# A change to a kernel

A Trainium2 kernel in Tile. Each change is traced through the code before it is run; then its result is given, and at the end why.

## The inputs

From the reference program:

~~~python
D_MODEL = 2048
BATCH = 1
SEQ = 256
DEPTH = 1
DEC_BATCH = 8
DEC_SEQ = 8
PAST_LEN = 2048
PAGE_SIZE = 128
MIX_WIDTH = D_MODEL
LRU_WIDTH = MIX_WIDTH // 2
LRU_BLOCKS = 8
LRU_BLOCK = LRU_WIDTH // LRU_BLOCKS
CONV_WIDTH = 4
LRU_C = 8.0
RWKV_WIDTH = MIX_WIDTH - LRU_WIDTH
RWKV_HEAD = 64
RWKV_HEADS = RWKV_WIDTH // RWKV_HEAD
DECAY_LORA = 64
A_LORA = 64
G_LORA = 160
SHIFT_WIDTH = 3 * RWKV_WIDTH + DECAY_LORA + A_LORA + G_LORA
P_TOTAL = 2 * LRU_WIDTH + SHIFT_WIDTH
RWKV_SPLITS = [RWKV_WIDTH, 2 * RWKV_WIDTH, 3 * RWKV_WIDTH,
               3 * RWKV_WIDTH + DECAY_LORA, 3 * RWKV_WIDTH + DECAY_LORA + A_LORA]
DECAY_SCALE = math.exp(-0.5)
N_MEM = 256
X_HEADS = 4
X_HEAD_DIM = D_MODEL // X_HEADS
D_FF = 4 * D_MODEL
LN_EPS = 1e-5
GN_EPS = 64e-5
ALPHA = (2 * DEPTH) ** 0.25
BETA = (8 * DEPTH) ** -0.25
kernel_name = "hymba_rglru_rwkv7_memxattn_step"
~~~

The reference program's inputs, by name, type and shape:

~~~text
x_prompt: float32 [1, 256, 2048]
x_sample: float32 [8, 8, 2048]
mem_prompt: float32 [1, 256, 2048]
cache_mem_k: float32 [1, 8, 256, 4, 512]
cache_mem_v: float32 [1, 8, 256, 4, 512]
state_lru_h: float32 [1, 8, 1024]
state_lru_conv: float32 [1, 8, 3, 1024]
state_rwkv_S: float32 [1, 8, 16, 64, 64]
state_rwkv_shift: float32 [1, 8, 3360]
w_in: float32 [1, 2048, 5408]
lru_conv_w: float32 [1, 4, 1024]
lru_conv_b: float32 [1, 1024]
lru_wa: float32 [1, 8, 128, 128]
lru_ba: float32 [1, 1024]
lru_wx: float32 [1, 8, 128, 128]
lru_bx: float32 [1, 1024]
lru_L: float32 [1, 1024]
rwkv_mu: float32 [1, 3360]
rwkv_w0: float32 [1, 1024]
rwkv_w_up: float32 [1, 64, 1024]
rwkv_a0: float32 [1, 1024]
rwkv_a_up: float32 [1, 64, 1024]
rwkv_g_up: float32 [1, 160, 1024]
rwkv_k_k: float32 [1, 1024]
rwkv_k_a: float32 [1, 1024]
rwkv_r_k: float32 [1, 16, 64]
rwkv_ln_w: float32 [1, 1024]
rwkv_ln_b: float32 [1, 1024]
w_out: float32 [1, 2048, 2048]
ln1_g: float32 [1, 2048]
ln1_b: float32 [1, 2048]
xa_wq: float32 [1, 2048, 2048]
xa_wk: float32 [1, 2048, 2048]
xa_wv: float32 [1, 2048, 2048]
xa_wo: float32 [1, 2048, 2048]
ln2_g: float32 [1, 2048]
ln2_b: float32 [1, 2048]
mlp_w1: float32 [1, 2048, 8192]
mlp_w2: float32 [1, 8192, 2048]
ln3_g: float32 [1, 2048]
ln3_b: float32 [1, 2048]
~~~

## The kernel

This version passes the check below. Parts that the changes do not touch are left out, as marked.

~~~python
import math
from contextlib import ExitStack
import numpy as np
import concourse.bass as bass
import concourse.tile as tile
from concourse import mybir
F32 = mybir.dt.float32
F32R = mybir.dt.float32r
AF = mybir.ActivationFunctionType
ALU = mybir.AluOpType
AX = mybir.AxisListType
PSUM = bass.MemoryType.PSUM
DRAM = bass.MemoryType.DRAM
D = 2048
NTOK = 320
NP = 256
# ... lines 17 to 20 left out
DECAY = math.exp(-0.5)
# ... lines 22 to 26 left out
WIN_TILES = []
# ... lines 28 to 30 left out
def _groups(n, first):
    g, m = [], 0
    while m < n:
        s = first if m == 0 else 1
        g.append((m, s))
        m += s
    return g
G_IN = _groups(len(WIN_TILES) - 2, 4) + [(len(WIN_TILES) - 2, 2)]
G_SQ = _groups(16, 4)
G_V = [(0, 4), (4, 4), (8, 4), (12, 4)]
# ... lines 41 to 50 stand in the diff
    p = np.arange(128)
    c[:, C_BO:C_BO + 128] = (p[:, None] // 64 == p[None, :] // 64)
    c[:, C_ONE:C_ONE + 128] = 1.0
    t = np.arange(64)
    low = (t[:, None] > t[None, :]).astype(np.float32)
    same = (t[:, None] // 8 == t[None, :] // 8).astype(np.float32)
    up, upi = low.T, low.T + np.eye(64, dtype=np.float32)
# ... lines 58 to 65 stand in the diff
for _name, _w in (("mu", 27), ("w0", 8), ("a0", 8), ("kk", 8), ("ka", 8), ("rk", 8), ("lnw", 8), ("lnb", 8),
                  ("cw0", 8), ("cw1", 8), ("cw2", 8), ("cw3", 8), ("cb", 8), ("ba", 8), ("bx", 8), ("lam", 8),
                  ("g1", 16), ("b1", 16), ("g2", 16), ("b2", 16), ("g3", 16), ("b3", 16),
                  ("h0", 64), ("sh", 216), ("cv", 192)):
    VEC[_name] = _n
    _n += _w
# ... lines 72 to 94 stand in the diff
        n = 1
        for d in out.shape[1:]:
            n *= d
# ... lines 98 to 115 stand in the diff
        end = max(self.free[e], t) + c
        self.free[e] = end
        if self.cur is not None:
            self.cur.t = end + 0.1
    def pick(self, n, costs):
        t = self.clock if self.cur is None else max(self.clock, self.cur.t)
        return min(costs, key=lambda e: max(self.free[e], t) + costs[e][0] + costs[e][1] * n)
    def dma(self, t=2.5):
        if self.cur is not None:
            self.cur.t = max(self.clock, self.cur.t) + t
    def add(self, gen, name=None, after=0.0, eng=None):
        self.tasks.append(Task(gen, name, self.clock + after, eng is None, eng))
    def run(self, gen, name=None):
        task = Task(gen, name, self.clock)
        self.tasks.append(task)
        self.step(task)
# ... lines 132 to 134 left out
        prev, self.cur = self.cur, task
# ... lines 136 to 144 left out
        self.cur = prev
# ... lines 146 to 172 left out
PE = "PE"
# ... lines 174 to 177 left out
        eng, e, sch = self._x
# ... lines 179 to 184 left out
class Stream:
    def __init__(self, nc, sch, A, tt, raw, hp, lp, srcs, ahead_load, ahead_conv):
        self.nc, self.sch, self.A, self.tt = nc, sch, A, tt
# ... lines 188 to 193 left out
        sch.poll = self.poll
# ... lines 195 to 214 left out
        cur, self.sch.cur = self.sch.cur, None
        self.A.copy(h, t)
        self.sch.cur = cur
# ... lines 218 to 220 left out
    def get(self, i):
        while self.n_load < min(len(self.srcs), i + 1 + self.al):
            self.load()
        while self.n_conv < min(self.n_load, i + 1 + min(i, self.ac)):
            self.conv()
        self.poll(i)
        return self.c.pop(i)
def body(ctx, tc, I, O):
    nc = tc.nc
    ctx.enter_context(tc.manual_schedule())
    sch = Sched()
    V, A, G, T = (Eng(e, n, sch) for e, n in ((nc.vector, "V"), (nc.scalar, "A"), (nc.gpsimd, "G"), (nc.tensor, "T")))
    mult, add, sub, mx = ALU.mult, ALU.add, ALU.subtract, ALU.max
    def cols(ap):
        n = 1
# ... lines 236 to 248 stand in the diff
    rawp = ctx.enter_context(tc.tile_pool(name="wraw", bufs=4))
    hp = ctx.enter_context(tc.tile_pool(name="wh", bufs=3))
    lp = ctx.enter_context(tc.tile_pool(name="wl", bufs=3))
    psp = ctx.enter_context(tc.tile_pool(name="ps", bufs=8, space=PSUM))
# ... lines 253 to 267 stand in the diff
        return E[:, DER[name] + i:DER[name] + i + w]
    sh_out = cst.tile([128, 27, 9], F32, name="sh_out")
    cv_out = cst.tile([128, 8, 9, 3], F32, name="cv_out")
    h_out = cst.tile([128, 8, 9], F32, name="h_out")
    srcs = []
    base = {}
    def reg(key, name, i0, n):
        base[key] = len(srcs)
        srcs.extend(I[name][i0 + i] for i in range(n))
# ... lines 277 to 288 left out
    def mm_piece(i, p, g, act, N, ps, after=None):
# ... lines 290 to 304 left out
    def mm_group(first, g, act, N, after=None):
        ps = [ax() for _ in range(g)]
# ... lines 307 to 318 left out
    class Act:
# ... lines 320 to 344 left out
        def put(self, kt, raw):
            h, l = self(kt)
            A.copy(h, raw)
            tt(l, raw, h.bitcast(F32), sub)
# ... lines 349 to 352 left out
    def derive():
        V.tensor_scalar(der("w0h", 0, 8), vec("w0", 0, 8), 0.5, None, op0=mult)
# ... lines 355 to 366 stand in the diff
        A.activation(t0, lam, AF.Abs)
        A.activation(t0, t0, AF.Exp, scale=-1.0)
        yield
        V.tensor_scalar(t1, t0, 2.0, None, op0=add)
        V.reciprocal(t1, t1)
        V.tensor_mul(t0, t0, t1)
        V.tensor_mul(t1, t0, t0)
        V.memset(t2, 1.0 / 17.0)
        for k in range(7, -1, -1):
            V.tensor_mul(t2, t2, t1)
            V.tensor_scalar(t2, t2, 1.0 / (2 * k + 1), None, op0=add)
            if k % 2:
                yield
        V.tensor_mul(t2, t2, t0)
        V.tensor_scalar(t3, lam, -1.0, 0.0, op0=mult, op1=mx)
        V.scalar_tensor_tensor(t3, t2, 2.0, t3, op0=mult, op1=add)
        V.tensor_scalar(der("sp8", 0, 8), t3, LRU_C, None, op0=mult)
        V.tensor_scalar(der("nsp8", 0, 8), t3, -LRU_C, None, op0=mult)
    mk = drp.tile([16, 128, NP], F32, name="mk")
    mv = drp.tile([128, 2, D], F32, name="mv")
    with ExitStack() as mx_ctx:
        tp = mx_ctx.enter_context(tc.tile_pool(name="tmp", bufs=NTMP))
# ... lines 389 to 396 stand in the diff
            nc.sync.dma_start(t, I["x"][kt // 2][:, kt % 2, :])
            if kt % 2 and st.n_load < 4:
# ... lines 399 to 412 stand in the diff
        for kt in range(1, 4):
# ... lines 414 to 420 stand in the diff
        bx = [drp.tile([45 * MS], F32, name=f"bx{i}") for i in range(2)]
        for i in range(2):
            nc.gpsimd.dma_start(bx[i][0:40960].rearrange("(p n) -> p n", p=128), d1)
            nc.gpsimd.dma_start(bx[i][40960:40960 + 5760].rearrange("(p n) -> p n", p=128), d1[:, :45])
        def blocks(t, h):
# ... lines 426 to 466 stand in the diff
            return ap.rearrange("p a s -> p (a s)")
        def loras(p):
            LW[p] = p2.tile([128, 128], F32, name="lw")
# ... lines 470 to 485 stand in the diff
            lw = LW.pop(p)
            k2 = tmp()
            A.activation(k2, zk, AF.Square, scale=vec("kk", p))
            pw, pa = ax(), ax()
# ... lines 490 to 547 stand in the diff
                             MU[:, 0:1].to_broadcast([128, 4, 2, 64]))
            sch.cur.t -= 1.0
# ... lines 550 to 560 stand in the diff
                V.tensor_mul(GM[:, i, 4], p4[i][:, 0:128].rearrange("p (a t) -> p a t", a=2), MU[:, 1])
            inv = {}
            sch.add(invert(p, GM, inv), ("inv", p), 0.5)
# ... lines 564 to 572 stand in the diff
            BT = p2.tile([128, 4, 128], F32, name="BT")
# ... lines 574 to 580 stand in the diff
            pv = ax()
            for c in range(4):
                for h in HS:
                    mm(pv[h, c * 64:c * 64 + 64], zv[h, c * 64:c * 64 + 64], ident[h, h])
            yield
            for i, h in enumerate(HS):
                copy(UV[h, :, i, :], pv[h, :256].rearrange("p (c i) -> p c i", c=4))
            bk_used.add(p)
            lg = p2.tile([128, 2, 128], F32, name="lg")
            nc.sync.dma_start(lg, I["lora"][p, :, 1:3])
            S0 = p2.tile([128, 8, 64], F32, name="S0")
            nc.sync.dma_start(S0, I["S0"][p])
            while "XT" not in inv:
                yield 1.0
            XT = inv["XT"]
            smp = {}
            sch.add(sample(p, S0, AR, XT, GM, B4, UV4, PT, smp), ("smp", p))
            yield PE
            po = ax()
# ... lines 600 to 615 stand in the diff
                for i, o in enumerate(HS[::-1]):
                    copy(UV[o, c, i, :], pr[o, 64:128])
                yield PE
                for i, h in enumerate(HS):
                    mm(pr[h, 128:192], BT[:, c, 64 * i:64 * i + 64], UV[:, c, i, :])
                Sn = p2.tile([128, 64], F32, name="S")
                if c:
# ... lines 623 to 633 stand in the diff
            o = tmp()
            A.copy(o[:, :NP], po[:, :NP])
# ... lines 636 to 665 stand in the diff
            yield
            for h in range(2):
                nc.sync.dma_start(blocks(bm[b], h), GM[HS[1 - h], h, :, 0, :])
            sch.dma()
            Mp = p1.tile([40, 16, 16], F32, name="Mp")
            Xp = p1.tile([40, 16, 16], F32, name="Xp")
            tt = p1.tile([40, 64], F32, name="tt")
            yield
# ... lines 674 to 692 stand in the diff
            sch.dma()
            yield
            Xn = p1.tile([128, 5, 64], F32, name="Xn")
            for h in range(2):
                nc.sync.dma_start(Xn[HS[1 - h]], blocks(bx[b], h))
            sch.dma()
            XT = p2.tile([128, 5, 64], F32, name="XT")
            yield
            V.transpose(XT.rearrange("p c s -> p (c s)"), Xn.rearrange("p c s -> p (c s)"))
            yield PE
            Q = [slice(32 * g, 32 * g + 32) for g in range(4)]
# ... lines 704 to 724 stand in the diff
            for c in range(5):
                for g in (0, 2):
                    mm(pz[Q[g + 1], c * 32:c * 32 + 32], GM[Q[g], 1 - g // 2, c, 0, 32:64], Xn[Q[g], c, 0:32])
            Z = p1.tile([128, 5, 32], F32, name="Z")
            for g in (1, 3):
                copy(Z[Q[g]], pz[Q[g], 0:160].rearrange("p (c s) -> p c s", c=5))
            yield PE
            px = ax()
            for c in range(5):
                for g in (0, 2):
                    mm(px[Q[g], c * 32:c * 32 + 32], Z[Q[g + 1], c, :], XT[Q[g + 1], c, 32:64])
# ... lines 736 to 739 left out
            res["XT"] = XT
        def sample(p, S0, AR, XT, GM, B4, UV, PT, res):
            RO = p1.tile([128, 2, 64], F32, name="RO")
            ro = ax()
            for b in range(8):
                for h in HS:
                    mm(ro[h, b * 16:b * 16 + 16], S0[h, b, :], AR[h, 4, :, b * 8:b * 8 + 8])
            yield
            copy(RO.rearrange("p a (b t) -> p a b t", t=8),
                 ro[:, 0:128].rearrange("p (b a t) -> p a b t", a=2, t=8))
            yield PE
# ... lines 751 to 756 stand in the diff
            yield PE
            for o in HS:
                mm(pr[o, 64:128], XT[o, 4, :], R[o, :])
            for i, o in enumerate(HS[::-1]):
                copy(UV[o, i], pr[o, 64:128])
            yield
            um = [p1.tile([128, 8, 64], F32, name=f"um{i}") for i in range(2)]
            for i in range(2):
                tt(um[i], UV[:, i:i + 1, :].to_broadcast([128, 8, 64]),
                                BM.unsqueeze(2).to_broadcast([128, 8, 64]), mult)
            sch.cur.t -= 2.0
# ... lines 768 to 776 stand in the diff
            pu = ax()
            for i, h in enumerate(HS):
                mm(pu[h, :], B4[:, i, :], um[i].rearrange("p b i -> p (b i)"))
# ... lines 780 to 782 left out
            tt(S0, S0, PT[:, 4:12].unsqueeze(2).to_broadcast([128, 8, 64]), mult)
            nc.gpsimd.dma_start(O["Ss"][p], S0)
        lru = {}
        def lru_load(i):
            if i < 8:
                lru["w", i] = p2.tile([128, 2, 128], F32, name="lruw")
                nc.sync.dma_start(lru["w", i], I["lru_w"][i])
        def lru_task(i, ue):
            lw = lru.pop(("w", i))
# ... lines 792 to 798 stand in the diff
            xc = tmp()
# ... lines 800 to 820 stand in the diff
            A.activation(ta, r, AF.Tanh, scale=der("sp8", i))
            A.activation(r, a, AF.Square)
# ... lines 823 to 829 stand in the diff
            r0 = r[:, NP:NTOK].rearrange("p (b t) -> p b t", t=8)[:, :, 0]
            t8 = p1.tile([128, 8], F32, name="t8")
            tt(t8, a0, vec("h0", 8 * i, 8), mult)
            tt(r0, r0, t8, add)
            G.memset(a0, 0.0)
# ... lines 835 to 842 stand in the diff
            q = r
# ... lines 844 to 853 stand in the diff
        z = {}
        def on_win(m, ps):
            kind, i = WIN_TILES[m]
            if m == 4:
                sch.drain("der")
            if kind == "c":
# ... lines 860 to 871 stand in the diff
                    sch.add(rwkv(i, z.pop(("r", i)), z.pop(("k", i)), z.pop(("v", i))), ("rwkv", i), 2.0)
# ... lines 873 to 879 stand in the diff
                G.memset(ue[:, 0:3], 0.0)
                G.tensor_copy(us[:, :, 0:3], vec("cv", 24 * i, 24).rearrange("p (b t) -> p b t", t=3))
                sch.drain(("lru", i - 1))
                sch.add(lru_task(i, ue), ("lru", i), 1.0)
            else:
                u = tmp()
                A.copy(u, ps[:, :NTOK])
                lru["u", i] = u
        lru_load(0)
        def mem_prod(kt):
            t = tmp(NP)
            nc.sync.dma_start(t, I["mem"][kt // 4][:, kt % 4, :])
            Mm.put(kt, t)
        Mm = Act(U[0:8], NP, prod=mem_prod)
        linear("w_in", G_IN, X, NTOK, on_win, lambda kt: Mm.need(kt) if kt % 4 == 3 and kt < 15 else None)
        def on_k(m, ps):
            t = tmp(NP)
            A.copy(t, ps[:, :NP])
            nc.gpsimd.dma_start(mk[m], t)
# ... lines 899 to 904 stand in the diff
        nc.gpsimd.dma_start(O["shift"], sh_out)
        nc.gpsimd.dma_start(O["conv"], cv_out)
        nc.gpsimd.dma_start(O["lru_h"], h_out)
    def v_group(g, first, pool):
        ps = [ax() for _ in range(2)]
        for p in range(8):
            h, l = st.get(first + p)
# ... lines 912 to 921 left out
            t = pool.tile([128, 2, 256], F32, name=("pr", "prs", "prT", "prTs")[2 * (g % 2) + m])
# ... lines 923 to 926 left out
    class Norm:
        def __init__(self, pool, gname, bname, dt):
# ... lines 929 to 931 left out
            self.cb = pool.tile([128, NTOK], F32, name="cb", bufs=1)
# ... lines 933 to 1032 left out
    RU = [lambda n, i=i: rp.tile([128, 4, n], F32R, tag=f"r{i}", name=f"r{i}") for i in range(8)]
    with ExitStack() as c:
        wp = c.enter_context(tc.tile_pool(name="n1", bufs=2, reuse_waits="tile"))
        sp = c.enter_context(tc.tile_pool(name="soft", bufs=1, reuse_waits="tile"))
# ... lines 1037 to 1119 left out
        def attend_prompt(h, q):
# ... lines 1121 to 1140 left out
            pr = sp.tile([128, 2, 256], F32, name="pr")
# ... lines 1142 to 1149 left out
            pt = ax()
# ... lines 1151 to 1158 left out
            prL = sp.tile([128, 2, 256], F32R, name="pr")
            V.tensor_sub(prL, pt.rearrange("p (m t) -> p m t", m=2), prT.bitcast(F32))
            yield PE
            for d2 in range(2):
                pa = ax()
# ... lines 1164 to 1177 left out
        def attend_sample(h, q):
# ... lines 1179 to 1189 left out
            pr = sp.tile([128, 2, 256], F32, name="prs")
            yield from softmax(ps, pr, "mxs")
            yield PE
            pt = ax()
# ... lines 1194 to 1201 left out
            for g2 in range(2):
                pa = ax()
# ... lines 1204 to 1212 left out
                pt = ax()
# ... lines 1214 to 1260 left out
        ps = [ax() for _ in range(6)]
# ... lines 1262 to 1269 left out
        for _ in n2.finish():
            pass
        X2 = Act(RU)
# ... lines 1273 to 1311 left out
        for _ in n3.finish():
# ... lines 1313 to 1323 left out
def _layout(a):
# ... lines 1325 to 1332 left out
    codes = np.zeros((D, 384), f)
    codes[:, :288] = w[:, base + 3072:]
    tiles = {"x": 0, "g": 1024, "r": base, "k": base + 1024, "v": base + 2048}
    cols = [codes[:, i * 128:i * 128 + 128] if k == "c" else w[:, tiles[k] + i * 128:tiles[k] + i * 128 + 128]
# ... lines 1337 to 1357 left out
    cv = a["cache_mem_v"][0].reshape(8, 2, 128, 4, 512)
    r["cache_v"] = cv.transpose(3, 0, 2, 1, 4)
    mu = np.zeros((27 * 128,), f)
    mu[:3360] = a["rwkv_mu"][0]
    sh = np.zeros((8, 27 * 128), f)
# ... lines 1363 to 1383 left out
def _unlayout(o):
# ... lines 1385 to 1390 left out
    cv = o["conv"].transpose(2, 3, 1, 0).reshape(9, 3, 1024)
    Sp = o["Sp"].reshape(16, 64, 64).transpose(0, 2, 1).reshape(1, 1, 16, 64, 64)
    Ss = o["Ss"].reshape(16, 64, 8, 64).transpose(2, 0, 3, 1).reshape(1, 8, 16, 64, 64)
    sh = o["shift"].transpose(2, 1, 0).reshape(9, 27 * 128)[:, :3360]
    out = (yp, ys, mk, mv, h[None, :1], cv[None, :1], Sp, sh[None, :1], h[None, 1:], cv[None, 1:], Ss, sh[None, 1:])
    return tuple(np.ascontiguousarray(x, dtype=np.float32) for x in out)
def kernel(**inputs):
# ... lines 1398 to 1401 left out
    I = {k: nc.dram_tensor("in_" + k, x.shape, mybir.dt.from_np(x.dtype), kind="ExternalInput").ap()
# ... lines 1403 to 1408 left out
~~~

## The check

Each version is built for the chip and then run in the instruction-level simulator with its race detector on. The run must end, and the outputs must be finite and agree with the reference within bounds. A version can fail by a data race, a semaphore race, a deadlock, NaN or inf, wrong values, a read of memory that it has not written, or a refusal by the build. The simulator fills memory that was never written with NaN and refuses most reads of bytes that still belong to an earlier tile. Tile gives a tile its slot at its first write; tiles of one tag take their slots in the order in which the code first writes them, while other ready work may be reordered; a deadlock over slots is found when the kernel is built.

## Change 1, to the kernel above

~~~diff
--- before.py
+++ after.py
@@ -41,10 +41,12 @@
 G_1 = _groups(16, 1)
 G_WK = _groups(16, 2)
 G_WO = [(0, 4), (4, 2)] + [(m, 1) for m in range(6, 16)]
-C_ID, C_BO, C_ONE, C_SEL, C_MU = 0, 128, 256, 384, 384 + 320
+C_ID, C_ONE, C_SEL, C_BO = 0, 128, 256, 256 + 512
+C_MU = C_BO + 128
 C_BM = C_MU + 256
-C_MB = C_BM + 8
-C_N = C_MB + 64
+C_CEN = C_BM + 8
+C_ODD = C_CEN + 128
+C_N = C_ODD + 1
 def _const_block():
     c = np.zeros((128, C_N), np.float32)
     c[:, C_ID:C_ID + 128] = np.eye(128)
@@ -58,8 +60,11 @@
     mu = np.stack([np.stack([up, upi], 1), np.stack([up * same, upi * same], 1)], 1)
     c[:, C_MU:C_MU + 256] = np.tile(mu.reshape(64, 256), (2, 1))
     c[:, C_BM:C_BM + 8] = (p[:, None] % 64 // 8 == np.arange(8)[None, :])
-    off = (t[:, None] // 32 == t[None, :] // 32) & (t[:, None] // 16 < t[None, :] // 16)
-    c[:, C_MB:C_MB + 64] = np.tile(off, (2, 1))
+    for j in range(4):
+        c[32 * j, C_SEL + 128 * j:C_SEL + 128 * j + 64] = 1.0
+        c[32 * j + 16, C_SEL + 128 * j + 64:C_SEL + 128 * j + 128] = 1.0
+    c[:, C_CEN:C_CEN + 128] = np.eye(128) - c[:, C_BO:C_BO + 128] / 64
+    c[:, C_ODD] = p % 32 >= 16
     return c
 VEC = {}
 _n = 0
@@ -72,23 +77,25 @@
 NVEC = _n
 DER = {}
 _n = 0
-for _name, _w in (("w0h", 8), ("a0h", 8), ("ka2", 8), ("ka1", 8), ("nba", 8), ("bxh", 8), ("sp8", 8), ("nsp8", 8),
-                  ("t0", 8), ("t1", 8), ("t2", 8), ("t3", 8), ("eps", 1), ("geps", 1), ("mdec", 1), ("pdec", 1)):
+for _name, _w in (("w0h", 8), ("a0h", 8), ("ka2", 8), ("ka1", 8), ("kkh", 8), ("sp8", 8), ("nsp8", 8),
+                  ("t0", 8), ("t1", 8), ("t2", 8), ("t3", 8), ("eps", 1), ("geps", 1), ("mdec", 1)):
     DER[_name] = _n
     _n += _w
 NDER = _n
-NTMP = 20
+NTMP = 18
 NPB = 3
 MARGIN = 0.3
 QUEUE = 1.2
 NKV = 8
 TB = 80
+TABLE = {AF.Exp: (0,), AF.Tanh: (0, 2), AF.Sigmoid: (2,), AF.Sqrt: (3,)}
 class Sched:
     def __init__(self):
         self.clock = 0.0
         self.free = {"V": 0.0, "A": 0.0, "G": 0.0}
         self.tasks = []
         self.cur = None
+        self.table = 0
         self.poll = lambda: None
     def account(self, e, op, a, k):
         out = a[0] if a else k["out"]
@@ -98,18 +105,24 @@
         if e == "T":
             m = a[1].shape[-1]
             if a[1].dtype == F32R:
-                c = max(n / 2400.0, 0.107)
+                c = (n + 32) / 2400.0
             else:
-                c = max(m / 128 * 0.214, 4 * n / 2400.0)
-                c *= 0.3 if m <= 32 else 0.75 if m <= 64 else 1.0
+                c = max(m / 128 * 0.107, 4 * n / 2400.0)
+                c *= 0.3 if m <= 32 else 0.55 if m <= 64 else 1.0
             self.clock += c
             if self.cur is not None:
                 self.cur.t = max(self.cur.t, self.clock + 0.2)
             return
         if e == "V":
-            c = 0.06 + 5.5e-3 * n if op == "reciprocal" else 0.12 + 1.06e-3 * n
+            c = (0.06 + 6.5e-3 * n if op == "reciprocal" else 0.12 + 2.3e-3 * n if op == "tensor_tensor_scan" else
+                 0.15 + 1.05e-3 * n)
         elif e == "A":
-            c = 0.22 + 0.75e-3 * n
+            c = 0.2 + 0.85e-3 * n
+            f = TABLE.get(a[2]) if op == "activation" else None
+            if f is not None:
+                if self.table not in f:
+                    self.table = f[0]
+                    c += 1.3
         else:
             c = 0.15 + 2.1e-3 * n
         t = self.clock if self.cur is None else max(self.clock, self.cur.t)
@@ -236,13 +249,14 @@
         for d in ap.shape[1:]:
             n *= d
         return n
+    pool_wait = [6.0]
     def copy(out, in_):
-        if sch.pick(cols(out), {"V": (0.12, 1.06e-3), "A": (0.22, 0.75e-3)}) == "V":
+        if sch.pick(cols(out), {"V": (0.15, 1.05e-3), "A": (0.2, 0.85e-3)}) == "V":
             V.tensor_copy(out, in_)
         else:
             A.copy(out, in_)
     def tt(out, a, b, op):
-        e = sch.pick(cols(out), {"V": (0.12, 1.06e-3), "G": (0.15, 2.1e-3)})
+        e = sch.pick(cols(out), {"V": (0.15, 1.05e-3), "G": (0.15 + pool_wait[0], 2.3e-3)})
         (V if e == "V" else G).tensor_tensor(out, a, b, op=op)
     cst = ctx.enter_context(tc.tile_pool(name="cst", bufs=1))
     up = ctx.enter_context(tc.tile_pool(name="units", bufs=1))
@@ -253,15 +267,11 @@
     drp = ctx.enter_context(tc.tile_pool(name="dr", bufs=1, space=DRAM))
     def ax():
         return psp.tile([128, 512], F32, name="ps")
-    K = cst.tile([128, C_N], F32, name="K")
+    K = cst.tile([128, C_BO], F32, name="K")
     W = cst.tile([128, NVEC], F32, name="W")
     E = cst.tile([128, NDER], F32, name="E")
     ident = K[:, C_ID:C_ID + 128]
-    bones = K[:, C_BO:C_BO + 128]
     ones = K[:, C_ONE:C_ONE + 128]
-    MU = K[:, C_MU:C_MU + 256].rearrange("p (c a t) -> p c a t", c=2, a=2)
-    BM = K[:, C_BM:C_BM + 8]
-    MB = K[:, C_MB:C_MB + 64]
     def vec(name, i, w=1):
         return W[:, VEC[name] + i:VEC[name] + i + w]
     def der(name, i=0, w=1):
@@ -355,12 +365,10 @@
         V.tensor_scalar(der("a0h", 0, 8), vec("a0", 0, 8), 0.5, None, op0=mult)
         V.tensor_scalar(der("ka2", 0, 8), vec("ka", 0, 8), 0.5, None, op0=mult)
         V.tensor_scalar(der("ka1", 0, 8), vec("ka", 0, 8), -0.5, 1.0, op0=mult, op1=add)
-        V.tensor_scalar(der("nba", 0, 8), vec("ba", 0, 8), -1.0, None, op0=mult)
-        V.tensor_scalar(der("bxh", 0, 8), vec("bx", 0, 8), 0.5, None, op0=mult)
+        V.tensor_scalar(der("kkh", 0, 8), vec("kk", 0, 8), -0.5, None, op0=mult)
         V.memset(der("eps"), LN_EPS)
         V.memset(der("geps"), GN_EPS)
         V.memset(der("mdec"), -0.5 * DECAY)
-        V.memset(der("pdec"), 0.5 * DECAY)
         yield
         lam = vec("lam", 0, 8)
         t0, t1, t2, t3 = (der(f"t{i}", 0, 8) for i in range(4))
@@ -389,8 +397,20 @@
         pp = mx_ctx.enter_context(tc.tile_pool(name="pair", bufs=NPB))
         p2 = mx_ctx.enter_context(tc.tile_pool(name="pair2", bufs=2))
         p1 = mx_ctx.enter_context(tc.tile_pool(name="one", bufs=1))
+        KM = p1.tile([128, C_N - C_BO], F32, name="KM")
+        def km_(c, n):
+            return KM[:, c - C_BO:c - C_BO + n]
+        bones, CEN, BM, ODD = km_(C_BO, 128), km_(C_CEN, 128), km_(C_BM, 8), km_(C_ODD, 1)
+        MU = km_(C_MU, 256).rearrange("p (c a t) -> p c a t", c=2, a=2)
+        omu = p1.tile([128, 27], F32, name="omu")
+        shm = p1.tile([128, 27, 8], F32, name="shm")
+        def derive0():
+            mu = vec("mu", 0, 27)
+            V.tensor_scalar(omu, mu, -1.0, 1.0, op0=mult, op1=add)
+            V.tensor_tensor(shm, vec("sh", 0, 216).rearrange("p (j b) -> p j b", b=8),
+                            mu.unsqueeze(2).to_broadcast([128, 27, 8]), op=mult)
         def tmp(n=NTOK):
-            return tp.tile([128, 352], F32, name="t")[:, :n]
+            return tp.tile([128, 356], F32, name="t")[:, :n]
         xr = {}
         def x_tile(kt):
             xr[kt] = t = tmp()
@@ -399,14 +419,15 @@
                 st.load()
             if kt == 7:
                 nc.sync.dma_start(W, I["vecs"])
-                nc.sync.dma_start(K, I["cst"])
+                nc.sync.dma_start(K, I["cst"][:, 0:C_BO])
+                nc.sync.dma_start(KM, I["cst"][:, C_BO:C_N])
         def x_prod(kt):
             while len(xr) < min(kt + 4, KT):
                 x_tile(len(xr))
             X.put(kt, xr[kt])
             if kt == 12:
+                derive0()
                 sch.add(derive(), "der", 1.0)
-                G.tensor_copy(bones_r, bones)
         X = Act(U[0:8], prod=x_prod)
         x_tile(0)
         st.load()
@@ -414,7 +435,9 @@
             x_tile(kt)
         code = p1.tile([128, NTOK], F32, name="code")
         sg = p1.tile([128, 2, NTOK], F32, name="sg")
+        d0 = p1.tile([128, NTOK], F32, name="d0")
         d1 = p1.tile([128, NTOK], F32, name="d1")
+        nc.gpsimd.memset(d0, 0.0)
         nc.gpsimd.memset(d1, 0.0)
         MS = 64 * 16 + 16
         bm = [drp.tile([45 * MS], F32, name=f"bm{i}") for i in range(2)]
@@ -426,41 +449,27 @@
             return bass.AP(tensor=t.tensor, offset=t.offset + 4 * h * MS, ap=[[64, 64], [8 * MS, 5], [1, 64]])
         def diag(t):
             return bass.AP(tensor=t.tensor, offset=t.offset, ap=[[MS, 40], [64, 16], [1, 16]])
+        def seqs(ap):
+            return ap[:, NP:NTOK].rearrange("p (b t) -> p b t", t=8)
         def shifted(j, ps, out):
-            ue = tmp(329)
-            us = ue[:, 257:329].rearrange("p (b t) -> p b t", t=9)
-            A.copy(ue[:, 1:257], ps[:, :NP])
-            A.copy(us[:, :, 1:9], ps[:, NP:NTOK].rearrange("p (b t) -> p b t", t=8))
-            V.memset(ue[:, 0:1], 0.0)
-            V.tensor_copy(us[:, :, 0:1], vec("sh", 8 * j, 8).unsqueeze(2))
-            dd = tmp(329)
-            tt(dd[:, 0:328], ue[:, 0:328], ue[:, 1:329], sub)
-            G.tensor_copy(sh_out[:, j, 0:1], ue[:, 256:257])
-            G.tensor_copy(sh_out[:, j, 1:9], us[:, :, 8:9].rearrange("p b o -> p (b o)"))
-            yield
-            V.scalar_tensor_tensor(out[:, :NP], dd[:, :NP], vec("mu", j), ue[:, 1:257], op0=mult, op1=add)
-            V.scalar_tensor_tensor(out[:, NP:NTOK].rearrange("p (b t) -> p b t", t=8),
-                                   dd[:, 257:329].rearrange("p (b t) -> p b t", t=9)[:, :, 0:8],
-                                   vec("mu", j), us[:, :, 1:9], op0=mult, op1=add)
+            A.activation(out, ps[:, :NTOK], AF.Identity, scale=omu[:, j:j + 1])
+            A.copy(sh_out[:, j, :], ps[:, 255:NTOK:8])
+            V.scalar_tensor_tensor(out[:, 1:NP], ps[:, 0:NP - 1], vec("mu", j), out[:, 1:NP], op0=mult, op1=add)
+            V.scalar_tensor_tensor(seqs(out)[:, :, 1:8], seqs(ps)[:, :, 0:7], vec("mu", j), seqs(out)[:, :, 1:8],
+                                   op0=mult, op1=add)
+            V.tensor_add(out[:, NP:NTOK:8], out[:, NP:NTOK:8], shm[:, j, :])
         def codes(i, ps):
             z = tmp()
-            yield from shifted(24 + i, ps, z)
+            shifted(24 + i, ps, z)
             yield
             if i == 0:
                 A.activation(code[0:64], z[0:64], AF.Tanh)
                 A.copy(code[64:128], z[64:128])
             else:
-                o = sg[:, i - 1, :]
-                A.activation(o, z, AF.Tanh, scale=0.5)
-                yield
-                V.tensor_scalar(o, o, 0.5, 0.5, op0=mult, op1=add)
-        def starts(ap):
-            return [ap[:, 0:NP].rearrange("p (c t) -> p c t", t=64)[:, :, 0],
-                    ap[:, NP:NTOK].rearrange("p (b t) -> p b t", t=8)[:, :, 0]]
+                A.activation(sg[:, i - 1, :], z, AF.Sigmoid)
         def c5(ap):
             return ap.rearrange("p (c t) -> p c t", t=64)
         HS = (slice(0, 64), slice(64, 128))
-        bones_r = p1.tile([128, 128], F32R, name="bones_r")
         LW = {}
         bk_used = set()
         def both(ap):
@@ -470,16 +479,16 @@
             nc.sync.dma_start(LW[p], I["lora"][p, :, 0])
         def mm(o, a, b, start=True, stop=True):
             T.matmul(o, a, b, start=start, stop=stop, skip_group_check=True)
-        def halves(x):
-            hl = [tp.tile([128, 352], F32R, name="t")[:, :NTOK] for _ in range(2)]
-            A.copy(hl[0], x)
-            tt(hl[1], x, hl[0].bitcast(F32), sub)
-            return hl
-        def head_sums(hl):
+        def head_sums(x):
             ps = ax()
-            T.matmul(ps[:, :NTOK], bones_r, hl[0], start=True, stop=False)
-            T.matmul(ps[:, :NTOK], bones_r, hl[1], start=False, stop=True)
-            return ps
+            for j in range(4):
+                mm(ps[32 * j:32 * j + 32, 0:TB], bones[:, 48:80], x[:, TB * j:TB * j + TB])
+            return ps[:, 0:TB]
+        def head_spread(x):
+            ps = ax()
+            for j in range(4):
+                mm(ps[:, TB * j:TB * j + TB], K[:, C_SEL + 128 * j:C_SEL + 128 * j + 128], x)
+            return ps[:, :NTOK]
         def rwkv(p, zr, zk, zv):
             while sch.alive("codes"):
                 yield 0.5
@@ -490,58 +499,59 @@
             T.matmul(pw[:, :NTOK], lw[0:64, :], code[0:64, :], start=True, stop=True)
             T.matmul(pa[:, :NTOK], lw[64:128, :], code[64:128, :], start=True, stop=True)
             yield
-            th, w, wi = tmp(), tmp(), tmp()
+            th, ta = tmp(), tmp()
+            X2 = p1.tile([128, 2, NTOK], F32, name="X2")
             A.activation(th, pw[:, :NTOK], AF.Tanh, scale=0.5, bias=der("w0h", p))
-            A.activation(w, th, AF.Exp, scale=-0.5 * DECAY, bias=der("mdec"))
-            A.activation(wi, th, AF.Exp, scale=0.5 * DECAY, bias=der("pdec"))
-            ta, km = th, tmp()
             A.activation(ta, pa[:, :NTOK], AF.Tanh, scale=0.5, bias=der("a0h", p))
-            A.activation(km, ta, AF.Identity, scale=der("ka2", p), bias=der("ka1", p))
-            for a, b in zip(starts(d1), starts(w)):
-                G.tensor_copy(a, b)
-                G.memset(b, 0.0)
-            yield PE
-            pn = ax()
-            T.matmul(pn[:, :NTOK], bones, k2, start=True, stop=True)
-            yield
-            G.tensor_scalar(ta, ta, -0.5, -0.5, op0=mult, op1=add)
-            V.tensor_mul(km, zk, km)
-            rk = tmp()
-            V.scalar_tensor_tensor(rk, zr, vec("rk", p), km, op0=mult, op1=mult)
-            kk = k2
-            V.tensor_scalar(kk, pn[:, :NTOK], 1e-24, None, op0=mx)
+            A.activation(X2[:, 0], ta, AF.Identity, scale=der("ka2", p), bias=der("ka1", p))
+            yield PE
+            pn = head_sums(k2)
+            for d, t0, t1 in ((d0, 1, None), (d1, 0, 1)):
+                for v, n in ((c5, NP), (seqs, NTOK)):
+                    A.activation(v(d[:, :n])[:, :, t0:t1], v(th[:, :n])[:, :, t0:t1], AF.Exp, scale=-0.5 * DECAY,
+                                 bias=der("mdec"))
+            yield
+            qn = p1.tile([128, TB], F32, name="qn")
+            V.tensor_scalar(qn, pn, 1e-24, None, op0=mx)
+            V.tensor_mul(X2[:, 0], zk, X2[:, 0])
+            A.activation(qn, qn, AF.Sqrt)
+            rk = th
+            V.scalar_tensor_tensor(rk, zr, vec("rk", p), X2[:, 0], op0=mult, op1=mult)
+            P = tmp(1 + NTOK)
+            G.memset(P[:, 0:1], 1.0)
+            V.tensor_tensor_scan(P[:, 1:], d0, d1, 0.0, op0=mult, op1=add)
+            P0, P1 = P[:, :NTOK], P[:, 1:]
+            V.reciprocal(qn, qn)
             yield PE
             pb = ax()
             T.matmul(pb[:, :NTOK], bones, rk, start=True, stop=True)
-            A.activation(kk, kk, AF.Sqrt)
-            yield
-            bv = pp.tile([128, NTOK], F32, name="bv")
-            V.tensor_mul(bv, zv, pb[:, :NTOK])
-            P, Pi = rk, w
-            V.tensor_tensor_scan(P, w, d1, 0.0, op0=mult, op1=add)
-            V.reciprocal(kk, kk)
-            V.scalar_tensor_tensor(kk, zk, vec("kk", p), kk, op0=mult, op1=mult)
-            yield
-            tt(wi, wi, kk, mult)
-            tt(kk, kk, ta, mult)
-            AR = pp.tile([128, 5, 2, 64], F32, name="AR")
+            pq = head_spread(qn)
+            yield
+            kk = k2
+            V.scalar_tensor_tensor(kk, zk, der("kkh", p), pq, op0=mult, op1=mult)
+            V.scalar_tensor_tensor(X2[:, 1], ta, 1.0, kk, op0=add, op1=mult)
             while p and p - 1 not in bk_used:
                 yield 0.5
             BK = p1.tile([128, 5, 2, 64], F32, name="BK")
-            sch.cur.t -= 1.6
-            V.reciprocal(Pi, P)
-            for i, h in enumerate(HS):
-                tt(BK[h, :, 1 - i, :], c5(kk[h]), c5(Pi[h]), mult)
-                tt(BK[h, :, i, :], c5(km[h]), c5(Pi[h]), mult)
-            V.tensor_mul(AR[:, :, 0, :], c5(P), c5(wi))
-            tt(AR[:, :, 1, :], c5(P), c5(zr), mult)
+            Pi = rk
+            V.reciprocal(Pi, P1)
+            V.tensor_tensor(BK.rearrange("p c a t -> p a c t"), X2.rearrange("p a (c t) -> p a c t", t=64),
+                            c5(Pi).unsqueeze(1).to_broadcast([128, 2, 5, 64]), op=mult)
+            AR = pp.tile([128, 5, 2, 64], F32, name="AR")
+            V.scalar_tensor_tensor(AR[:, :, 0, :], c5(P0), -2.0, c5(kk), op0=mult, op1=mult)
+            A.activation(AR[:, 0:4, 0, 0:1], c5(kk)[:, 0:4, 0:1], AF.Copy, scale=-2.0)
+            A.activation(AR[:, 4, 0, 0:64:8], kk[:, NP:NTOK:8], AF.Copy, scale=-2.0)
+            V.tensor_mul(AR[:, :, 1, :], c5(P1), c5(zr))
             GM = pp.tile([128, 2, 5, 2, 64], F32, name="GM")
-            yield PE
-            pg = []
-            for i, h in enumerate(HS):
-                pg.append(ax())
-                for c in range(4):
-                    mm(pg[i][:, c * 128:c * 128 + 128], both(BK[h, c]), AR[h, c, :, :])
+            def slots(i):
+                return (HS[i], 0), (HS[1 - i], 1)
+            yield PE
+            pg = [ax(), ax()]
+            for c in range(4):
+                for s in range(2):
+                    for i, h in enumerate(HS):
+                        o, a = slots(i)[s]
+                        mm(pg[i][o, c * 128:c * 128 + 128], BK[h, c, a, :], AR[h, c, :, :])
             yield
             for i in range(2):
                 V.tensor_mul(GM[:, i, 0:4], pg[i].rearrange("p (c a t) -> p c a t", c=4, a=2),
@@ -550,11 +560,16 @@
             yield PE
             B4 = pp.tile([128, 2, 64], F32, name="B4")
             UV4 = pp.tile([128, 2, 64], F32, name="UV4")
-            p4 = []
+            p4 = [ax(), ax()]
+            for s in range(2):
+                for i, h in enumerate(HS):
+                    o, a = slots(i)[s]
+                    mm(p4[i][o, 0:128], BK[h, 4, a, :], AR[h, 4, :, :])
+            for s in range(2):
+                for i, h in enumerate(HS):
+                    o, a = slots(i)[s]
+                    mm(p4[i][o, 128:192], BK[h, 4, a, :], ident[h, h])
             for i, h in enumerate(HS):
-                p4.append(ax())
-                mm(p4[i][:, 0:128], BK[h, 4, :, :], AR[h, 4, :, :])
-                mm(p4[i][:, 128:192], BK[h, 4, :, :], ident[h, h])
                 mm(p4[i][h, 192:256], zv[h, 256:320], ident[h, h])
             yield
             for i, h in enumerate(HS):
@@ -564,9 +579,11 @@
             for i, h in enumerate(HS):
                 copy(B4[:, i], p4[i][:, 128:192])
                 copy(UV4[h, i], p4[i][h, 192:256])
+            bv = pp.tile([128, NTOK], F32, name="bv")
+            V.tensor_mul(bv, zv, pb[:, :NTOK])
             PT = pp.tile([128, 12], F32, name="PT")
-            G.tensor_copy(PT[:, 0:4], c5(P)[:, 0:4, 63])
-            G.tensor_copy(PT[:, 4:12], P[:, NP:NTOK].rearrange("p (b t) -> p b t", t=8)[:, :, 7])
+            G.tensor_copy(PT[:, 0:4], c5(P1)[:, 0:4, 63])
+            G.tensor_copy(PT[:, 4:12], seqs(P1)[:, :, 7])
             while sch.alive(("rwkv", p - 2)):
                 yield 1.0
             yield PE
@@ -574,7 +591,10 @@
             UV = p2.tile([128, 4, 2, 64], F32, name="UV")
             pt = ax()
             for c in range(4):
-                mm(pt[:, c * 128:c * 128 + 128], both(BK[:, c]), ident)
+                for s in range(2):
+                    for i, h in enumerate(HS):
+                        o, a = slots(i)[s]
+                        mm(pt[o, c * 128 + 64 * i:c * 128 + 64 * i + 64], BK[h, c, a, :], ident[h, h])
             yield
             copy(BT, pt.rearrange("p (c x) -> p c x", c=4))
             yield PE
@@ -600,16 +620,16 @@
             S = None
             for c in range(4):
                 pr = ax()
+                if c:
+                    for i, h in enumerate(HS):
+                        mm(pr[HS[1 - i], 0:64], AR[h, c, 0, :], S[h, :], True, False)
                 for i, h in enumerate(HS):
-                    o = HS[1 - i]
-                    if c:
-                        mm(pr[o, 0:64], AR[h, c, 0, :], S[h, :], True, False)
-                    mm(pr[o, 0:64], GM[h, i, c, 0, :], UV[h, c, i, :], not c, True)
+                    mm(pr[HS[1 - i], 0:64], GM[h, i, c, 0, :], UV[h, c, i, :], not c, True)
                 R = p2.tile([128, 64], F32, name="R")
                 copy(R, pr[:, 0:64])
                 if c:
                     ts_ = p2.tile([128, 64], F32, name="ts")
-                    G.tensor_scalar(ts_, S, PT[:, c:c + 1], None, op0=mult)
+                    A.mul(ts_, S, PT[:, c:c + 1])
                 yield PE
                 for o in HS:
                     mm(pr[o, 64:128], XT[o, c, :], R[o, :])
@@ -623,11 +643,11 @@
                     V.scalar_tensor_tensor(Sn, pr[:, 128:192], PT[:, c:c + 1], ts_, op0=mult, op1=add)
                 else:
                     V.tensor_scalar(Sn, pr[:, 128:192], PT[:, 0:1], None, op0=mult)
+                if c:
+                    for h in HS:
+                        mm(po[h, c * 64:c * 64 + 64], S[h, :], AR[h, c, 1, :], True, False)
                 for i, h in enumerate(HS):
-                    q = po[h, c * 64:c * 64 + 64]
-                    if c:
-                        mm(q, S[h, :], AR[h, c, 1, :], True, False)
-                    mm(q, UV[:, c, i, :], GM[:, i, c, 1, :], not c, True)
+                    mm(po[h, c * 64:c * 64 + 64], UV[:, c, i, :], GM[:, i, c, 1, :], not c, True)
                 S = Sn
                 yield PE
             nc.gpsimd.dma_start(O["Sp"][p], S)
@@ -636,30 +656,28 @@
             while "po" not in smp:
                 yield 1.0
             A.copy(o[:, NP:NTOK], smp["po"][:, 0:64])
-            yield
-            o2 = halves(o)
-            yield PE
-            pmn = head_sums(o2)
-            yield
-            V.scalar_tensor_tensor(o, pmn[:, :NTOK], -1.0 / 64, o, op0=mult, op1=add)
+            yield PE
+            pc = ax()
+            T.matmul(pc[:, :NTOK], CEN, o, start=True, stop=True)
             yield
             q = tmp()
-            A.activation(q, o, AF.Square)
-            q2 = halves(q)
-            yield PE
-            pvr = head_sums(q2)
-            yield
-            A.activation(q, pvr[:, :NTOK], AF.Sqrt, scale=1.0 / 64, bias=der("geps"))
-            yield
-            V.reciprocal(q, q)
-            yield
-            tt(o, o, q, mult)
-            G.tensor_scalar(o, o, vec("lnw", p), vec("lnb", p), op0=mult, op1=add)
-            tt(o, o, bv, add)
-            yield PE
+            A.activation(q, pc[:, :NTOK], AF.Square)
+            A.copy(o, pc[:, :NTOK])
+            yield PE
+            pvr = head_sums(q)
+            yield
+            qn = p1.tile([128, TB], F32, name="qg")
+            A.activation(qn, pvr, AF.Sqrt, scale=1.0 / 64, bias=der("geps"))
+            yield
+            V.reciprocal(qn, qn)
+            yield PE
+            pq = head_spread(qn)
             pg = ax()
             T.matmul(pg[:, :NTOK], lg[:, 0, :], sg[:, 0, :], start=True, stop=False)
             T.matmul(pg[:, :NTOK], lg[:, 1, :], sg[:, 1, :], start=False, stop=True)
+            yield
+            V.scalar_tensor_tensor(o, o, vec("lnw", p), pq, op0=mult, op1=mult)
+            V.scalar_tensor_tensor(o, o, vec("lnb", p), bv, op0=add, op1=add)
             V.tensor_mul(yt(8 + p), o, pg[:, :NTOK])
         def invert(p, GM, res):
             b = p % 2
@@ -674,19 +692,15 @@
             nc.sync.dma_start(Mp, diag(bm[b]))
             Mp = Mp.rearrange("p c r -> p r c")
             sch.dma()
-            Mb = p1.tile([128, 5, 64], F32, name="Mb")
-            for h in range(2):
-                o = HS[1 - h]
-                G.tensor_tensor(Mb[o], GM[o, h, :, 0, :], MB[o, None, :].to_broadcast([64, 5, 64]), op=mult)
             nc.gpsimd.memset(Xp, 0.0)
             nc.gpsimd.memset(Xp.rearrange("p t s -> p (t s)")[:, 0:256:17], 1.0)
             yield
             for j in range(15):
                 r, w = 15 - j, j + 1
                 o = tt[:, :r * w].rearrange("p (r w) -> p r w", w=w)
-                V.tensor_tensor(o, Mp[:, j + 1:, j:j + 1].to_broadcast([40, r, w]),
+                G.tensor_tensor(o, Mp[:, j + 1:, j:j + 1].to_broadcast([40, r, w]),
                                 Xp[:, j:j + 1, 0:w].to_broadcast([40, r, w]), op=mult)
-                V.tensor_tensor(Xp[:, j + 1:, 0:w], Xp[:, j + 1:, 0:w], o, op=add)
+                G.tensor_tensor(Xp[:, j + 1:, 0:w], Xp[:, j + 1:, 0:w], o, op=add)
                 if j % 5 == 4:
                     yield
             nc.sync.dma_start(diag(bx[b]), Xp)
@@ -704,21 +718,20 @@
             pz = ax()
             for c in range(5):
                 for g in range(4):
-                    k = 32 * (g % 2)
-                    mm(pz[Q[g], c * 32:c * 32 + 32], Mb[Q[g], c, k:k + 32], Xn[Q[g], c, k:k + 32])
+                    k, q = 32 * (g % 2), slice(32 * g, 32 * g + 16)
+                    mm(pz[Q[g], c * 16:c * 16 + 16], GM[q, 1 - g // 2, c, 0, k:k + 32], Xn[q, c, k:k + 16])
             Z = p1.tile([128, 5, 32], F32, name="Z")
-            copy(Z, pz[:, 0:160].rearrange("p (c s) -> p c s", c=5))
+            A.mul(Z[:, :, 0:16], pz[:, 0:80].rearrange("p (c s) -> p c s", c=5), ODD)
             yield PE
             px = ax()
             for c in range(5):
                 for g in range(4):
                     k = 32 * (g % 2)
-                    mm(px[Q[g], c * 32:c * 32 + 32], Z[Q[g], c, :], XT[Q[g], c, k:k + 32])
+                    mm(px[32 * g:32 * g + 16, c * 16:c * 16 + 16], Z[Q[g], c, 0:16], XT[Q[g], c, k + 16:k + 32])
             yield
             for g in range(4):
-                k = 32 * (g % 2)
-                V.tensor_add(XT[Q[g], :, k:k + 32], XT[Q[g], :, k:k + 32],
-                             px[Q[g], 0:160].rearrange("p (c s) -> p c s", c=5))
+                k, q = 32 * (g % 2), slice(32 * g, 32 * g + 16)
+                copy(XT[q, :, k + 16:k + 32], px[q, 0:80].rearrange("p (c s) -> p c s", c=5))
             V.transpose(Xn.rearrange("p c s -> p (c s)"), XT.rearrange("p c s -> p (c s)"))
             yield PE
             pz = ax()
@@ -751,6 +764,7 @@
             pr = ax()
             for i, h in enumerate(HS):
                 mm(pr[HS[1 - i], 0:64], RO[h, 0, :], ident[h, h], True, False)
+            for i, h in enumerate(HS):
                 mm(pr[HS[1 - i], 0:64], GM[h, i, 4, 0, :], UV[h, i, :], False, True)
             R = p1.tile([128, 64], F32, name="R4")
             copy(R, pr[:, 0:64])
@@ -768,9 +782,9 @@
             yield PE
             po = ax()
             for i, h in enumerate(HS):
-                o = po[h, 0:64]
-                mm(o, UV[:, i, :], GM[:, i, 4, 1, :], True, False)
-                mm(o, ident[h, h], RO[h, 1, :], False, True)
+                mm(po[h, 0:64], UV[:, i, :], GM[:, i, 4, 1, :], True, False)
+            for h in HS:
+                mm(po[h, 0:64], ident[h, h], RO[h, 1, :], False, True)
             res["po"] = po
             yield 1.5
             yield PE
@@ -792,7 +806,7 @@
             us = ue[:, 259:347].rearrange("p (b t) -> p b t", t=11)
             cx = tmp(347)
             cv = cx[:, 0:344]
-            G.tensor_scalar(cv, ue[:, 0:344], vec("cw0", i), vec("cb", i), op0=mult, op1=add)
+            A.activation(cv, ue[:, 0:344], AF.Identity, scale=vec("cw0", i), bias=vec("cb", i))
             yield
             V.scalar_tensor_tensor(cv, ue[:, 1:345], vec("cw1", i), cv, op0=mult, op1=add)
             V.scalar_tensor_tensor(cv, ue[:, 2:346], vec("cw2", i), cv, op0=mult, op1=add)
@@ -800,21 +814,18 @@
             V.scalar_tensor_tensor(xc[:, :NP], ue[:, 3:259], vec("cw3", i), cx[:, :NP], op0=mult, op1=add)
             V.scalar_tensor_tensor(xc[:, NP:NTOK].rearrange("p (b t) -> p b t", t=8), us[:, :, 3:11], vec("cw3", i),
                                    cx[:, 259:347].rearrange("p (b t) -> p b t", t=11)[:, :, 0:8], op0=mult, op1=add)
-            nc.gpsimd.tensor_copy(cv_out[:, i, 0, :], ue[:, 256:259])
-            nc.gpsimd.tensor_copy(cv_out[:, i, 1:9, :], us[:, :, 8:11])
+            A.copy(cv_out[:, i, :, :], ue[:, 256:355].rearrange("p (b t) -> p b t", t=11)[:, :, 0:3])
             yield PE
             pa, px = ax(), ax()
             T.matmul(pa[:, :NTOK], lw[:, 0, :], xc, start=True, stop=True)
             T.matmul(px[:, :NTOK], lw[:, 1, :], xc, start=True, stop=True)
             yield
             r, ti = tmp(), tmp()
-            A.activation(r, pa[:, :NTOK], AF.Exp, scale=-1.0, bias=der("nba", i))
-            A.activation(ti, px[:, :NTOK], AF.Tanh, scale=0.5, bias=der("bxh", i))
+            A.activation(r, pa[:, :NTOK], AF.Sigmoid, bias=vec("ba", i))
+            A.activation(ti, px[:, :NTOK], AF.Sigmoid, bias=vec("bx", i))
             lru_load(i + 1)
             yield
-            V.tensor_scalar(r, r, 1.0, None, op0=add)
-            V.reciprocal(r, r)
-            V.scalar_tensor_tensor(ti, ti, 1.0, xc, op0=add, op1=mult)
+            V.tensor_mul(ti, ti, xc)
             yield
             a, ta = tmp(), tmp()
             A.activation(a, r, AF.Exp, scale=der("nsp8", i))
@@ -823,7 +834,7 @@
             yield
             V.scalar_tensor_tensor(r, r, 1.0, ta, op0=add, op1=mult)
             yield
-            A.activation(r, r, AF.Sqrt, scale=0.25)
+            A.activation(r, r, AF.Sqrt)
             yield
             tt(r, r, ti, mult)
             a0 = a[:, NP:NTOK].rearrange("p (b t) -> p b t", t=8)[:, :, 0]
@@ -835,8 +846,7 @@
             yield
             h = ta
             V.tensor_tensor_scan(h, a, r, 0.0, op0=mult, op1=add)
-            nc.gpsimd.tensor_copy(h_out[:, i, 0:1], h[:, 255:256])
-            nc.gpsimd.tensor_copy(h_out[:, i, 1:9], h[:, NP:NTOK].rearrange("p (b t) -> p b t", t=8)[:, :, 7])
+            A.copy(h_out[:, i, :], h[:, 255:NTOK:8])
             while ("u", i) not in lru:
                 yield 1.0
             u = lru.pop(("u", i))
@@ -844,10 +854,9 @@
             yield
             A.activation(q, u, AF.Square)
             yield
-            G.tensor_scalar(q, q, 0.044715, 1.0, op0=mult, op1=add)
-            tt(q, q, u, mult)
-            yield
-            A.activation(q, q, AF.Tanh, scale=math.sqrt(2.0 / math.pi))
+            V.scalar_tensor_tensor(q, q, 1.0 / 0.044715, u, op0=add, op1=mult)
+            yield
+            A.activation(q, q, AF.Tanh, scale=0.044715 * math.sqrt(2.0 / math.pi))
             yield
             V.scalar_tensor_tensor(q, q, 1.0, u, op0=add, op1=mult)
             V.scalar_tensor_tensor(yt(i), q, 0.5, h, op0=mult, op1=mult)
@@ -860,12 +869,7 @@
                 sch.run(codes(i, ps), "codes")
             elif kind in "rkv":
                 t = tmp()
-                g = shifted({"r": 0, "k": 8, "v": 16}[kind] + i, ps, t)
-                if m < 4:
-                    sch.run(g, "codes")
-                else:
-                    for _ in g:
-                        pass
+                shifted({"r": 0, "k": 8, "v": 16}[kind] + i, ps, t)
                 z[kind, i] = t
                 if kind == "v":
                     sch.drain(("rwkv", i - NPB))
@@ -873,7 +877,7 @@
                 elif kind == "r":
                     loras(i)
             elif kind == "x":
-                ue = tmp(347)
+                ue = tmp(355)
                 us = ue[:, 259:347].rearrange("p (b t) -> p b t", t=11)
                 A.copy(ue[:, 3:259], ps[:, :NP])
                 A.copy(us[:, :, 3:11], ps[:, NP:NTOK].rearrange("p (b t) -> p b t", t=8))
@@ -899,6 +903,7 @@
             nc.gpsimd.dma_start(O["mem_k"][m], t)
         linear("wk", G_WK, Mm, NP, on_k)
         sch.drain()
+        pool_wait[0] = 0.0
         nc.gpsimd.memset(K[:, C_SEL:C_SEL + 512], 0.0)
         for j in range(4):
             nc.gpsimd.memset(K[32 * j:32 * j + 1, C_SEL + 128 * j:C_SEL + 128 * j + 128], 1.0)
~~~

### Trace

1. The hunks in order.
- Constants: K shrinks to `C_BO` = 768 columns, and a new KM holds bones, MU, BM, CEN and ODD. `C_SEL` becomes four selector blocks.
- DER loses nba, bxh and pdec and gains kkh. NTMP goes 20 to 18, and tmp width 352 to 356.
- The cost model and `pool_wait` change.
- New p1 tiles are KM, omu, shm, d0, X2, qn and qg; bones_r and Mb go.
- `shifted` reads PSUM directly.
- `head_sums` is packed into quadrants, with a new `head_spread`.
- rwkv changes its scan, AR and BK, and the matmul order into pg, p4, pt, pr and po.
- The normalisation uses CEN.
- `invert` changes its 16-wide merge.
- `sample` reorders matmuls.
- The LRU uses Sigmoid and merged output copies.

2. Constants. C_SEL = 256, C_BO = 768, C_MU = 896, C_BM = 1152, C_CEN = 1160, C_ODD = 1288, C_N = 1289. KM has 521 columns. The later `memset(K[:, C_SEL:C_SEL + 512], 0.0)` ends at 768, exactly K's width. K and KM are each filled by a DMA at kt 7. omu and shm are written by `derive0()` at kt 12, after W, and before `on_win` can run. Closed.

3. Space in floats. Added: 521+27+216+320+640+80+80 = 1884. Removed: 632 from tmp, 264 from K, 128 for bones_r, 320 for Mb, 9 from E. The net is about +531 floats, or 2.1 KB. The total cannot be formed because many tiles are left out.

4. `shifted`. `ps[:, 255:NTOK:8]` gives 255, 263, ..., 319, nine columns for `sh_out[:, j, :]`. Column 0 of out keeps (1-mu)*ps, with a zero predecessor. Sample columns 256, 264, ..., 312 gain sh*mu. Each VectorE instruction has one PSUM tensor input, which is what the Trainium skill's PSUM page allows. Closed.

5. Packed sums. `bones[:, 48:80]` has 16 columns of each head, so quadrant j holds head 0 in rows 32j..32j+15 and head 1 in the next 16, for tokens 80j..80j+79. The selector rows 32j and 32j+16 spread them back to columns 80j. All 128 partitions of qn are written before the spread. Start flags in other quadrants, or on finished columns, clear nothing still accumulating. Values agree.

6. The scan. d0 is zero at starts and w elsewhere; d1 is w at starts and zero elsewhere. P[0] is memset to 1, and P0 is the shifted product. At chunk and sample starts, AR is overwritten with -2*kk. Since kk carries -0.5, AR0 is the normalised k times the previous product, as the old P*wi*kk was. X2[:, 1] is (ta+1)*kk = -a*k, also as before. BK now has slot 0 = km and slot 1 = the a-term for both heads. `slots(i)` puts km on HS[i] and the other on HS[1-i], which is the old partition placement. Values close.

7. Single-buffered X2 and d0/d1: could rwkv(p+1) write them while rwkv(p) still needs them? Between the d0 write and the scan there are plain yields. X2 is held across `while p and p - 1 not in bk_used`. Starting p+1 needs three further projection tiles and the drain of rwkv(p-2). The stepping rule is in left-out lines. A slot deadlock is possible but is not shown.

8. `invert`. GM rows 0..15 of each block times Xn give M = 32 outputs, so pz has all partitions in columns 0:80. ODD zeroes the upper rows, which replaces Mb's mask. Then px rows 32g..32g+15, columns c*16, are copied to the block's off-diagonal, which was zero after the diagonal load. Row group g writes quadrant g only. Closed.

9. LRU. `ue[:, 256:355]` splits as nine groups of 11. The first three columns of each are 256..258, 267..269, ..., 344..346, all written; columns 347..354 are never read. The sigmoids replace the exp and tanh forms, with the 0.25 gone. Gelu: 0.044715*(q+1/0.044715)*u is the old argument. Closed.

10. PSUM writes by row tile. With 64-row operands, HS[0] and HS[1] are two row tiles. In pg and p4, head i writes bank `pg[i]` or `p4[i]` only, so different row tiles use different banks. In pr, row 0 writes HS[1] and row 1 writes HS[0] in both loops; the XT products wait on R, which is copied from pr. po has S[h] into po[h]. These close.

11. pt. The old line was `mm(pt[:, c * 128:c * 128 + 128], both(BK[:, c]), ident)`, contracting over all 128 rows, so no row tiling existed. The new one is `mm(pt[o, c * 128 + 64 * i:...], BK[h, c, a, :], ident[h, h])`, with one bank pt for both heads. For c = 0:
- s=0, i=0: row 0 to HS[0], columns 0:64.
- s=0, i=1: row 1 to HS[1], columns 64:128.
- s=1, i=0: row 0 to HS[1], columns 0:64.
- s=1, i=1: row 1 to HS[0], columns 64:128.

The second and third are adjacent, from different row tiles, into the same bank and the same partitions 64..127. c = 1 opens with row 0 to HS[0] right after row 1 to HS[0]; c = 3 repeats the pattern.

12. Does anything order those pairs? All operands (BK and ident) are ready, and no `yield` or read of pt stands between them. The order is queue order alone. The Trainium skill's page on PSUM says that different row tiles may not access one bank at the same time, that software must order them, and that two such writes into one bank and quadrant raise a collision even at disjoint columns. The TensorE page has matmuls on different row groups running concurrently, a few ns apart. Finishing in program order does not separate their writes. This stays open as a conflict.

13. Weighing. Values, shapes and written-before-read all close. The slot pressure from X2 and 18 tmp tiles is only possible. The pt transposes recur for every p and c with nothing ordering them, so a PSUM bank conflict between row tiles is the likeliest first failure. The remaining doubt is whether the simulator reports two writes of one engine as a conflict.

Verdict before the run: it fails with a data race (chance of passing: 40 in 100).

### Result

The version failed with a data race.

~~~text
PsumBankConflict: PSUM bank conflict (core 0): PE WRITE(ps_1066) and the earlier PE WRITE(ps_1066) both use PSUM bank 5, partitions 64-95, and nothing orders them: the earlier instruction is PE instruction #533 and engine PE is only synchronized with PE instructions through #473. PSUM collision: two Tensor Engine matmuls from different row tiles (stationary operands at SBUF partitions 64 and 0, tiling mode 64x64) write the same PSUM bank quadrant (partitions 64-127 and 64-127) without ordering. The PE array runs different row tiles of one tiling mode concurrently; on trn2 this is NRT error 1004 (PSUM_COLLISION) at 4 or more fp32 columns per matmul and silently wrong sums at 1-2 columns.
Prior Instruction I-1068 :  PE Matmult out=[dt.float32@ps_1066_set+32832:[[512, 64], [1, 64]]] in=[dt.float32@K_77_set+49216:[[768, 64], [1, 64]], dt.float32@BK_843_set+40960:[[640, 64], [1, 64]]] start_tensor_calc=True stop_tensor_calc=True tile_size=(64, 64) tile_position=(64, 64) 
Current Instruction I-1069 :  PE Matmult out=[dt.float32@ps_1066_set+32768:[[512, 64], [1, 64]]] in=[dt.float32@K_77_set:[[768, 64], [1, 64]], dt.float32@BK_843_set+64:[[640, 64], [1, 64]]] start_tensor_calc=True stop_tensor_calc=True tile_size=(64, 64) tile_position=(0, 64) 
~~~

## Trying a fix

Steps 11 and 12 found this fault: I-1068 and I-1069 are their second and third products into `pt` (ps_1066), stationary `BK` rows from partitions 64 and 0, both writing partitions 64-127 of bank 5. Queue order alone does not separate them; one row tile would.

~~~diff
--- before.py
+++ after.py
@@ -595,5 +595,5 @@
                     for i, h in enumerate(HS):
                         o, a = slots(i)[s]
-                        mm(pt[o, c * 128 + 64 * i:c * 128 + 64 * i + 64], BK[h, c, a, :], ident[h, h])
+                        mm(pt[o, c * 128 + 64 * i:c * 128 + 64 * i + 64], BK[:, c, a, :], ident[:, h])
             yield
             copy(BT, pt.rearrange("p (c x) -> p c x", c=4))
~~~

With `BK[:, c, a, :]` and `ident[:, h]` each product contracts over all 128 rows, so `pt` sees one row tile; the identity's zeros drop the other head. Output shapes, columns and partitions stay, and no bank or tile is added. The other printed products on half the rows keep each bank quadrant to one row tile, or are separated by a copy. A later value or scheduling fault, hidden until now, is the remaining risk. Chance of passing: 82 in 100.

The patched version passed the check.

The pass confirms step 12's reading: with `BK[:, c, a, :]` and `ident[:, h]` every product into `pt` is a full-row one, and the outputs still agree with the reference. The patch cures the fault. It gives up the separate row tiles of the two heads in these transposes, and keeps the new `BK` slots. No second place needed mending in the printed code. The patched version was not run on a chip.

## Why change 1 failed

The deciding rule stands in the Trainium skill's PSUM page: TensorE writes from different row tiles of one tiling mode into one bank quadrant need ordering that software supplies. Before the change, `both(BK[:, c])` against the full `ident` contracted over all 128 rows, so these lines had no row tiles to collide. The fault is real on trn2: the page measured error 1004 at 4 or more fp32 columns, and each product here has 64.

The trace in hindsight. Steps 11 and 12 decided it, and both hold on the conflict.

Step 12 says the page has a collision "even at disjoint columns". The page measured disjoint columns for pairs of different engines; for row tiles it goes by bank × quadrant. The simulator did report this pair, whose columns are disjoint.

Step 4 says "Each VectorE instruction has one PSUM tensor input"; the last one in `shifted`, the `V.tensor_add` with `shm`, has none, which the rule allows as well.

Step 7 says "Between the d0 write and the scan there are plain yields"; the printed code has one `yield` there. Its slot doubt rested on left-out scheduler lines. The runs settle it: the program was built, and the patched version keeps X2, d0, d1 and NTMP and passes.

Step 13's doubt whether two writes of one engine are reported is also settled: they are.

To carry over. When a full 128-row matmul is split into 64-row ones, list the row tile, bank and output partitions of each product in issue order; products from different row tiles of one tiling mode that write one bank quadrant need a wait or an explicit drain between them, separate banks or quadrants, or operands that leave one row tile, such as a contraction over all rows.
